# A change to a kernel

A Trainium2 kernel in raw Bass. Each change is traced through the code before it is run; then its result is given, and at the end why.

## The inputs

From the reference program:

~~~python
D_MODEL = 1024
BATCH = 1
SEQ = 1024
DEPTH = 1
DEC_BATCH = 1
DEC_SEQ = 64
PAST_LEN = 128
CHUNK = 64
N_META = 16
N_HEADS = 4
HEAD_K = 64
HEAD_V = 128
RET_K = N_HEADS * HEAD_K
RET_V = N_HEADS * HEAD_V
GLA_K = N_HEADS * HEAD_K
GLA_V = N_HEADS * HEAD_V
GLA_RANK = 16
GATE_NORM = 16.0
ROPE_BASE = 10000.0
N_GROUPS = 4
EXPERTS_PER_GROUP = 8
N_EXPERTS = N_GROUPS * EXPERTS_PER_GROUP
TOP_K_INNER = 2
D_EXPERT = 512
MOE_BLOCK = 128
NORM_EPS = 1e-6
PROJ_SIZES = (RET_K, RET_K, RET_V, RET_V, GLA_K, GLA_K, GLA_V, GLA_V, GLA_RANK, D_MODEL, D_MODEL)
D_PROJ = 2 * (2 * RET_K + 2 * RET_V) + GLA_RANK + 2 * D_MODEL
kernel_name = "hybrid_retention_gla_hiermoe_stream_step"
_drawn_inputs = setup_inputs
def setup_inputs(seed: int = 0) -> dict:
    key = jax.random.key(seed)
    ks = jax.random.split(key, 22)
    f32 = jnp.float32
    nrm = lambda k, shape, scale: jax.random.normal(k, shape, f32) * scale
    st = (DEPTH, DEC_BATCH, N_HEADS, HEAD_K, HEAD_V)
    return {
        "x_prompt": nrm(ks[0], (BATCH, SEQ, D_MODEL), 1.0),
        "x_sample": nrm(ks[1], (DEC_BATCH, DEC_SEQ, D_MODEL), 1.0),
        "state_ret": nrm(ks[2], st, 0.5),
        "state_gla": nrm(ks[3], st, 0.5),
        "meta_tokens": nrm(ks[4], (N_META, D_MODEL), 1.0),
        "g_mix": 1.0 + nrm(ks[5], (DEPTH, D_MODEL), 0.01),
        "w_in": nrm(ks[6], (DEPTH, D_MODEL, D_PROJ), D_MODEL ** -0.5),
        "w_gla_gk2": nrm(ks[7], (DEPTH, GLA_RANK, GLA_K), GLA_RANK ** -0.5),
        "b_gla_gk": nrm(ks[8], (DEPTH, GLA_K), 0.1),
        "g_gla_norm": 1.0 + nrm(ks[9], (DEPTH, HEAD_V), 0.01),
        "w_br_ret": nrm(ks[10], (DEPTH, RET_V, D_MODEL), RET_V ** -0.5),
        "w_br_gla": nrm(ks[11], (DEPTH, GLA_V, D_MODEL), GLA_V ** -0.5),
        "w_out": nrm(ks[12], (DEPTH, D_MODEL, D_MODEL), D_MODEL ** -0.5),
        "g_ffn": 1.0 + nrm(ks[13], (DEPTH, D_MODEL), 0.01),
        "w_router_group": nrm(ks[14], (DEPTH, D_MODEL, N_GROUPS), D_MODEL ** -0.5),
        "b_router_group": nrm(ks[15], (DEPTH, N_GROUPS), 0.01),
        "w_router_expert": nrm(ks[16], (DEPTH, D_MODEL, N_EXPERTS), D_MODEL ** -0.5),
        "b_router_expert": nrm(ks[17], (DEPTH, N_EXPERTS), 0.01),
        "w_exp_gate": nrm(ks[18], (DEPTH, N_EXPERTS, D_MODEL, D_EXPERT), D_MODEL ** -0.5),
        "w_exp_up": nrm(ks[19], (DEPTH, N_EXPERTS, D_MODEL, D_EXPERT), D_MODEL ** -0.5),
        "w_exp_down": nrm(ks[20], (DEPTH, N_EXPERTS, D_EXPERT, D_MODEL), D_EXPERT ** -0.5),
        "g_final": 1.0 + nrm(ks[21], (D_MODEL,), 0.01),
    }
def setup_inputs(seed=0):
    import zlib
    import numpy as np
    out = dict(_drawn_inputs(seed))
    spreads = {}
    factors = {'state_gla': 64.0,
     'g_mix': 3.242,
     'g_gla_norm': 6.138,
     'g_ffn': 8.362,
     'b_router_group': 47.153,
     'b_router_expert': 5.828,
     'g_final': 29.98}
    for name, (base, spread) in spreads.items():
        noise = np.random.default_rng([zlib.crc32(name.encode()), seed]).standard_normal(out[name].shape)
        drawn = base * np.exp(spread * noise) if base else spread * noise
        out[name] = __import__('jax').numpy.asarray(drawn.astype(out[name].dtype))
    for name, factor in factors.items():
        out[name] = (out[name] * factor).astype(out[name].dtype)
    return out
~~~

## The kernel

This version passes the check below. Parts that the changes do not touch are left out, as marked.

~~~python
from contextlib import ExitStack
import numpy as np
import concourse.bass as bass
from concourse import mybir
ALU = mybir.AluOpType
ACT = mybir.ActivationFunctionType
AX = mybir.AxisListType
F32 = mybir.dt.float32
F32R = mybir.dt.float32r
I32 = mybir.dt.int32
U32 = mybir.dt.uint32
P = 128
D = 1024
DC = D // P
CHUNK = 64
N_META = 16
SEQ = 1024
DEC_SEQ = 64
PAST_LEN = 128
HEADS = 4
HK = 64
# ... lines 22 to 25 left out
ROWS = DEC_SEQ + CHUNK + SEQ
FIRST_META = DEC_SEQ + CHUNK - N_META
TILES = ROWS // P
TPS = 3
SUPER = TILES // TPS
# ... lines 31 to 34 left out
RET_ITEMS = HEADS * TPS
# ... lines 36 to 45 left out
EXPERTS = GROUPS * PER_GROUP
DE = 512
EC = DE // P
TB = 96
PAIRS = 2 * (N_META + SEQ + DEC_SEQ)
MAX_BLOCKS = PAIRS // TB + EXPERTS
MAX_PER_EXPERT = -(-(PAIRS // 2) // TB)
LIST = (MAX_BLOCKS + 1) * TB
DUMP = LIST
EP = 6
EPC = 2048
BIG = 1e30
SEED = 4
C_IDENT, C_DMAT, C_TRI, C_LOW = 0, 128, 128 + HEADS * 128, 256 + HEADS * 128
C_KDEC = C_LOW + 128
C_QDEC = C_KDEC + 2 * HEADS
C_IND = C_QDEC + HEADS
# ... lines 63 to 69 stand in the diff
C_TRI32I = C_TRI32 + EXPERTS
C_IOTAB = C_TRI32I + EXPERTS
# ... lines 72 to 74 left out
def shape_constants():
# ... lines 76 to 88 left out
    c[:, C_LOW:C_LOW + P] = r[:, None] < r[None, :]
    c[:CHUNK, C_IND] = 1
    c[CHUNK:, C_IND + 1] = 1
    row = np.arange(TILES)[None, :] * P + r[:, None]
    valid = (row < DEC_SEQ) | (row >= FIRST_META)
# ... lines 94 to 101 stand in the diff
    e = np.arange(EXPERTS)
    c[:EXPERTS, C_TRI32:C_TRI32 + EXPERTS] = (e[:, None] < e[None, :]) * float(TB)
    c[:EXPERTS, C_TRI32I:C_TRI32I + EXPERTS] = e[:, None] <= e[None, :]
    c[:, C_IOTAB:C_IOTAB + 64] = np.arange(64)
    pos = np.where(row < DEC_SEQ, PAST_LEN + row, row - DEC_SEQ - CHUNK).astype(np.float32)
    inv = (ROPE_BASE ** (-2.0 * np.arange(HK // 2) / HK)).astype(np.float32)
    ang = (pos[:, :, None] * inv).astype(np.float64)
    rot = np.concatenate([np.cos(ang), -np.sin(ang), np.sin(ang)], axis=-1)
# ... lines 110 to 124 stand in the diff
        limit = 229344
        place = [base]
        def at(name, shape, dt=F32):
            size = 4 * int(np.prod(shape[1:]))
            t = nc.alloc_sbuf_tensor_at(name, list(shape), dt, offset=place[0])
            place[0] += -(-size // 32) * 32
            assert place[0] <= limit, (name, place[0])
            return t
        def sem(name):
            return ctx.enter_context(nc.semaphore(name))
# ... lines 135 to 139 left out
        oT_at = place[0]
        oT = [at(f"oT{i}", [P, NHB, TOK], F32R) for i in range(2)]
        oT_end = place[0]
        h2T = at("h2T", [P, TPS * D])
        place[0] = oT_end
# ... lines 145 to 150 stand in the diff
        gffn = at("gffn", [P, D])
        ggla = at("ggla", [P, HV])
# ... lines 153 to 174 left out
        place[0] = z_at
# ... lines 176 to 181 left out
        place[0] = z_at
        mz = at("mz", [P, 3, TOK])
        assert place[0] <= z_end
        place[0] = z_end
# ... lines 186 to 191 left out
        place[0] = keep_base
        est = [at(f"est{i}", [P, EPC]) for i in range(EP)]
        assert place[0] <= oT_end
        place[0] = oT_end
        whi = [at(f"whi{i}", [P, EPC], F32R) for i in range(EP)]
        wlo = [at(f"wlo{i}", [P, EPC], F32R) for i in range(EP)]
        gX = at("gX", [TB, D])
        xT = [at(f"xT{i}", [P, DC, TB], F32R) for i in range(2)]
        sgate = at("sgate", [TB, DE])
# ... lines 201 to 214 stand in the diff
        gmask = at("gmask", [P, TILES, EXPERTS])
        pen = at("pen", [P, TILES, EXPERTS])
# ... lines 217 to 225 left out
        ex = at("ex", [P, TILES])
        den = at("den", [P, TILES])
        g1 = at("g1", [P, TILES])
        g2 = at("g2", [P, TILES])
        oh = [at(f"oh{k}", [P, TILES, EXPERTS]) for k in range(2)]
        both = at("both", [P, TILES, EXPERTS])
        runs = at("runs", [P, TILES + 1, EXPERTS])
        ones = at("ones", [P, P])
# ... lines 234 to 238 left out
        bcmp = at("bcmp", [EXPERTS, 64])
        pstart = at("pstart", [P, EXPERTS])
# ... lines 241 to 254 stand in the diff
        ps = ctx.enter_context(nc.psum_tensor("ps", [P, 8, 512], F32))
        ident = cst[:, C_IDENT:C_IDENT + P]
# ... lines 257 to 315 left out
        log_mm = sem("log_mm")
        log_add = sem("log_add")
# ... lines 318 to 323 stand in the diff
        block = part.enter_context(nc.Block())
        def tot(s, per, n):
            return s * per + (SEED + n)
        V = slice(2 * HK, 2 * HK + HV)
        G = slice(2 * HK + HV, HW)
# ... lines 329 to 343 left out
        def _(sp):
            sp.dma_start(cst[:], consts).then_inc(cst_in, 16)
            for j in range(TPS):
                sp.dma_start(H[j][:], x_all[j]).then_inc(x_in[j], 16)
            for dst_, src_ in ((gmix[:], g_mix.partition_broadcast(P)), (gffn[:], g_ffn.partition_broadcast(P)),
# ... lines 349 to 354 stand in the diff
                    sp.wait_ge(w_lo, SEED + r - STAGE + 1)
                sp.dma_start(stage[r % STAGE][:], wmix[r]).then_inc(w_in[r % STAGE], 16)
            with sp.Fori(0, SUPER) as s:
                for r in range(AHEAD, NP_SB + AHEAD):
                    if r == PIECE0[W_Z]:
                        sp.wait_ge(n2_h, s * TPS + SEED)
                        for j in range(TPS):
                            rows = x_all[bass.ds(s * TPS + j, 1)].rearrange("o p d -> p (o d)")
                            sp.wait_ge(x2_st[j], s * 16 + 16)
                            sp.dma_start(XR[j][:], rows).then_inc(xr_in[j], 16)
                        sp.wait_ge(n1_tr, tot(s, TPS, TPS))
                        sp.wait_ge(n2_tr, s * TPS + SEED)
                        for j in range(TPS):
                            rows = x_all[bass.ds(s * TPS + (TPS + j), 1)].rearrange("o p d -> p (o d)")
                            sp.wait_ge(h2_st[j], s * 16 + 16)
                            sp.dma_start(H[j][:], rows).then_inc(x_in[j], 16)
                    sp.wait_ge(w_lo, s * NP_SB + (SEED + r - STAGE + 1))
                    sp.dma_start(stage[r % STAGE][:], wmix[r % NP_SB]).then_inc(w_in[r % STAGE], 16)
            sp.wait_ge(s_upd, SUPER * ITEMS + SEED)
# ... lines 374 to 382 stand in the diff
                act.wait_ge(x_in[j], s_ * 16 + 16)
                if not first:
# ... lines 385 to 388 left out
                act.activation(scr, H[j][:], ACT.Square, accum_out=ssq[:, j:j + 1]).then_inc(n1_sum, 1)
# ... lines 390 to 406 left out
            for k_, sm_ in ((SEED, p_cp), (SEED, silu), (SEED, qkT_cp), (SEED, z_sig), (SEED, og_act), (SEED, n2_sum),
                            (SEED, oT_hi), (SEED, mT_hi), (SEED, w_hi), (SEED, hT_hi), (SEED, gate_cp), (SEED, gate_l), (SEED, dec_e)):
                act.sem_inc(sm_, k_)
# ... lines 410 to 416 left out
            with act.Fori(0, SUPER) as s:
                splits = split_hi(W_HEAD + 1, s)
                next(splits)
                for i in range(ITEMS + 5):
                    if i < ITEMS:
# ... lines 422 to 424 left out
                        act.activation(pS[:, i % 4, :], ps[:, i % 2, 0:HW], ACT.Copy).then_inc(p_cp, 1)
                        act.wait_ge(p_cp, tot(s, ITEMS, i + 1))
                        act.activation(pS[:, i % 4, G], pS[:, i % 4, G], ACT.Silu).then_inc(silu, 1)
                    if 1 <= i <= ITEMS:
# ... lines 429 to 433 left out
                        act.activation(qT(k, 0, n), ps[0:HK, B_T, 0:n], ACT.Copy,
                                       scale=1.0 if k < RET_ITEMS else HK ** -0.5).then_inc(qkT_cp, 1)
# ... lines 436 to 442 left out
                    if RET_ITEMS + 3 <= i <= ITEMS + 2:
# ... lines 444 to 446 left out
                        act.activation(sq, ps[:, B_O, 0:HV], ACT.Square,
                                       accum_out=mv[:, k % 2, 1:2]).then_inc(stat, 1)
                    if i in (RET_ITEMS - 1, ITEMS - 1):
                        m = 0 if i < RET_ITEMS else 1
                        act.wait_ge(s_upd, tot(s, ITEMS, i - 1))
                        act.dma_start(raw_out[bass.ds(s * 2 + m, 1)].rearrange("o k h v -> k (o h v)"),
                                      RAW[:, :, :].rearrange("k h v -> k (h v)")).then_inc(raw_st, 16)
                    if i >= 5:
                        k = i - 5
                        act.wait_ge(o_tr, tot(s, ITEMS, k + 1))
                        act.activation(oT[0][:, k // TPS, (k % TPS) * P:(k % TPS + 1) * P],
                                       ps[:, B_OT, 0:P], ACT.Copy).then_inc(oT_hi, 1)
                    if i == 0:
                        act.wait_ge(glr_mm, s + (SEED + 1))
                        act.activation(glrT[0:RANK, :], ps[0:RANK, B_G, 0:TOK], ACT.Copy).then_inc(glr_cp, 1)
# ... lines 462 to 465 left out
                    if i == 2:
                        act.wait_ge(gate_mm, s * 2 + (SEED + 2))
                        act.activation(la[:, 2, :], ps[:, B_G, 0:256], ACT.Copy).then_inc(gate_cp, 1)
# ... lines 469 to 472 left out
                        act.activation(gaf, gaf, ACT.Exp, scale=-1.0).then_inc(gate_l, 1)
# ... lines 474 to 488 left out
                def mt_evac(d):
                    act.wait_ge(m_sum, tot(s, DC, d + 1))
                    act.activation(mT[0][:, d, :], mz[:, 2, :], ACT.Copy).then_inc(mT_hi, 1)
# ... lines 492 to 513 left out
                for j in range(TPS):
# ... lines 515 to 517 left out
                    act.activation(scr, XR[j][:], ACT.Square, accum_out=ssq[:, 3 + j:4 + j]).then_inc(n2_sum, 1)
# ... lines 519 to 523 left out
                for j in range(TPS):
                    act.wait_ge(n2_tr, tot(s, TPS, j + 1))
# ... lines 526 to 532 stand in the diff
        def _(pool):
            def rms(j, col, total, out_sem, in_sem, value):
                pool.wait_ge(in_sem, value)
                pool.tensor_tensor(vn[:, col:col + 1], ssq[:, col:col + 1], half[:, 3:4], ALU.add)\
# ... lines 537 to 548 left out
            for sm_ in (kd_done, sgn_pool, rstd, m_sum, n2_rstd):
                pool.sem_inc(sm_, SEED)
            for j in range(TPS):
                rms(j, j, None, n1_rstd, n1_sum, j + 1)
            with pool.Fori(0, SUPER) as s:
                pool.sem_clear(pool_step)
                step[0] = 0
                for i in range(ITEMS + 4):
                    if i < ITEMS:
                        h = i // TPS
                        if i < RET_ITEMS:
                            pool.wait_ge(tr_u, s * ITEMS + (SEED + i - 1))
                            pool.wait_ge(rot, s * RET_ITEMS + (SEED + i + 1))
                            for c in range(2):
                                f = C_KDEC + c * HEADS + h
                                ins = pool.tensor_tensor(kd[:, i % 2, c, :], qk[:, i % 2, HK:2 * HK],
                                                         cst[:, f:f + 1].to_broadcast([P, HK]), ALU.mult)
                            ins.then_inc(kd_done, 1)
                        else:
                            pool.wait_ge(silu, tot(s, ITEMS, i + 1))
                            pool.tensor_tensor(pS[:, i % 4, G], pS[:, i % 4, G], ggla[:], ALU.mult).then_inc(sgn_pool, 1)
# ... lines 570 to 580 left out
                for d in range(DC):
                    pool.wait_ge(m_part, tot(s, DC, d + 1))
                    pool.wait_ge(mT_lo, s * DC + (SEED + d))
                    pool.tensor_tensor(mz[:, 2, :], mz[:, 0, :], mz[:, 1, :], ALU.add).then_inc(m_sum, 1)
# ... lines 585 to 589 left out
        def _(vec):
            step = [0]
            def mark(ins):
                step[0] += 1
                ins.then_inc(vec_step, 1)
                return step[0]
# ... lines 596 to 599 left out
            def hT_lo_part(j, s_):
                for g in range(2):
                    vec.wait_ge(hT_hi, s_ * (2 * TPS) + (SEED + 2 * j + g + 1))
                    o = (slice(None), slice(4 * g, 4 * g + 4), slice(j * P, (j + 1) * P))
                    vec.tensor_tensor(hT[1][o], ps[:, GB[j] + g, :].rearrange("p (c t) -> p c t", c=4),
                                      hT[0][o].bitcast(F32), ALU.subtract).then_inc(hT_lo, 1)
            def split_lo(w, s):
                for q in range(PIECES[w]):
# ... lines 608 to 610 left out
                    vec.tensor_tensor(whl[w % 2][1][o], stage[r % STAGE][:], whl[w % 2][0][o].bitcast(F32),
                                      ALU.subtract).then_inc(w_lo, 1)
                    yield
            vec.wait_ge(cst_in, 16 * 8)
            for sm_ in (w_lo, rot, sT_cp, s_upd, t_vec, oT_lo, m_part, mT_lo, x2_add, n2_h, log_add, hT_lo):
                vec.sem_inc(sm_, SEED)
            for w_, n_ in ((gmix, D), (gffn, D), (ggla, HV)):
                vec.tensor_scalar(w_[:], w_[:], float(n_) ** 0.5, None, ALU.mult).then_inc(g_scaled, 1)
# ... lines 619 to 630 left out
            with vec.Fori(0, SUPER) as s:
# ... lines 632 to 635 left out
                for i in range(ITEMS + 5):
                    if i < ITEMS:
                        h, j = i // TPS, i % TPS
                        if i < RET_ITEMS:
# ... lines 640 to 653 left out
                            vec.tensor_tensor(qk[:, i % 2, :], qk[:, i % 2, :], rt[:], ALU.add).then_inc(rot, 1)
                        else:
# ... lines 656 to 661 left out
                            for c in range(2):
                                r = slice(c * CHUNK, (c + 1) * CHUNK)
                                ins = vec.tensor_tensor(kd[r, i % 2, c, :], pS[r, i % 4, HK:2 * HK],
                                                        edec[r, j, hh:hh + HK], ALU.mult)
                            ins.then_inc(kd_done, 1)
                    if 1 <= i <= ITEMS:
# ... lines 668 to 674 left out
                        for c in range(2):
                            u = ps[0:HK, B_U, c * HV:(c + 1) * HV]
                            if j == 0 and c == 0:
                                if h % HEADS == 0:
                                    vec.wait_ge(raw_st, s * 32 + (16 + h // HEADS * 16))
# ... lines 680 to 692 left out
                            ins = vec.scalar_tensor_tensor(nxt, cur, dec, u, ALU.mult, ALU.add)
# ... lines 694 to 696 left out
                            vec.wait_ge(vec_step, mark(ins))
                            cur = nxt
                            if j == 0:
                                nxt = SW[:, k % 4, 0, :]
                                vec.wait_ge(vec_step, mark(vec.tensor_scalar(nxt, cur, keep[:], None, ALU.mult)))
# ... lines 702 to 709 left out
                    if 3 <= i <= ITEMS + 2:
# ... lines 711 to 713 left out
                        if k < RET_ITEMS:
                            hh = k // TPS
                            vec.wait_ge(vec_step, mark(vec.tensor_scalar(
                                ob[:], ps[:, B_O, 0:HV], cst[:, C_QDEC + hh:C_QDEC + hh + 1], None, ALU.mult)))
                            vec.wait_ge(vec_step, mark(vec.tensor_tensor(ob[:], ob[:], ps[:, B_O, HV:2 * HV], ALU.add)))
# ... lines 719 to 791 left out
                for j in range(TPS):
                    vec.wait_ge(log_mm, tot(s, TPS, j + 1))
                    vec.tensor_tensor(logits[:, bass.ds(s * TPS + j, 1), 0:36].rearrange("p o n -> p (o n)"),
                                      ps[:, j % 2, 0:36], rb[:], ALU.add).then_inc(log_add, 1)
# ... lines 796 to 826 left out
        def _(pe):
# ... lines 828 to 838 left out
            for sm_ in (tr_u, o_mm, o_tr, n1_tr, n2_tr, log_mm, proj, zr_mm, glr_mm, gate_mm, dec_mm, out_mm, score):
                pe.sem_inc(sm_, SEED)
            for sm_ in (*x2_st, *h2_st, raw_st):
                pe.sem_inc(sm_, 16)
# ... lines 843 to 845 left out
            with pe.Fori(0, SUPER) as s:
# ... lines 847 to 854 left out
                for i in range(ITEMS + 5):
# ... lines 856 to 888 left out
                    if 3 <= i <= ITEMS + 2:
# ... lines 890 to 897 left out
                        else:
                            pe.sem_inc(pe_seen, 1)
# ... lines 900 to 984 left out
        r_in = sem("r_in")
        r_vec = sem("r_vec")
# ... lines 987 to 1006 stand in the diff
            pool.wait_ge(r_ready, 7)
            for t in range(TILES):
                for k in range(2):
                    pool.indirect_dma_start(out=list_dram, out_offset=bass.IndirectOffsetOnAxis(ap=dst[:, k, t:t + 1], axis=0),
                                            in_=tokid[:, t, k, :], in_offset=None).then_inc(l_st, 16)
            pool.wait_ge(l_st, 16 * 2 * TILES)
        @block2.vector
        def _(vec):
            n = [0]
            def link(ins):
                n[0] += 1
                ins.then_inc(r_vec, 1)
                vec.wait_ge(r_vec, n[0])
            def mark(ins):
                n[0] += 1
                ins.then_inc(r_vec, 1)
            def by_tile(ap):
                return ap.unsqueeze(1).to_broadcast([P, TILES, EXPERTS])
            def by_expert(ap, e=EXPERTS):
# ... lines 1026 to 1032 stand in the diff
            for t in range(TILES):
                mark(vec.max_index(gi8[:, t, :], gm8[:, t, :], logits[:, t, 32:40]))
            vec.wait_ge(r_vec, n[0])
            link(vec.tensor_copy(gif[:], gi8[:, :, 0]))
            link(vec.tensor_tensor(gmask[:], by_tile(cst3(C_GRP, EXPERTS)), by_expert(gif[:]), ALU.is_equal))
            mark(vec.tensor_scalar(pen[:], gmask[:], BIG, -BIG, ALU.mult, ALU.add))
# ... lines 1039 to 1047 left out
            vec.tensor_tensor(dd[:], em8[:, :, 1], em8[:, :, 0], ALU.subtract).then_inc(r_ready, 1)
# ... lines 1049 to 1053 left out
            for t in range(TILES):
                ins = vec.tensor_tensor(runs[:, t + 1, :], runs[:, t, :], both[:, t, :], ALU.add)
                if t < TILES - 1:
                    link(ins)
            ins.then_inc(r_ready, 1)
# ... lines 1059 to 1062 left out
            vec.tensor_scalar(nbb[:], ones[0:EXPERTS, :], nbc[:], None, ALU.mult).then_inc(r_ready, 1)
# ... lines 1064 to 1066 left out
            vec.tensor_scalar(bcmp[:], cst[0:EXPERTS, C_IOTAB:C_IOTAB + 64], bend[:], None, ALU.is_ge)\
               .then_inc(r_ready, 1)
            link(vec.tensor_tensor(rank[:], ps[:, 0, 0:TILES * EXPERTS].rearrange("p (t e) -> p t e", t=TILES),
                                   by_tile(pstart[:]), ALU.add))
            for k in range(2):
                link(vec.tensor_tensor(pick[:], oh[k][:], rank[:], ALU.mult))
                link(vec.tensor_reduce(dstf[:, k, :], pick[:], AX.X, ALU.add))
            link(vec.tensor_tensor(dstf[:], dstf[:], cst3(C_DUMP, 2 * TILES).rearrange("p (k t) -> p k t", k=2), ALU.add))
            vec.wait_ge(r_mm, 3)
# ... lines 1076 to 1097 stand in the diff
            pe.matmul(ps[0:EXPERTS, 3, 0:1], cst[0:EXPERTS, C_TRI32I:C_TRI32I + EXPERTS], nbc[:], start=True, stop=True)\
              .then_inc(r_mm, 1)
# ... lines 1100 to 1109 stand in the diff
        pool_seen = sem("pool_seen")
        gx_in = sem("gx_in")
# ... lines 1112 to 1119 left out
        y_act = sem("y_act")
        y_vec = sem("y_vec")
        y_st = sem("y_st")
        part.close()
        block3 = part.enter_context(nc.Block())
# ... lines 1125 to 1151 stand in the diff
            def rows_of(b, first=False):
                if not first:
                    pool.wait_ge(gx_in, b * 16)
                pool.dma_start(tix[:], list_dram[bass.ds(b * TB, TB)]).then_inc(tix_in, 16)
            def gather(b, first=False):
                pool.wait_ge(tix_in, b * 16 + 16)
                if not first:
                    pool.wait_ge(gx_tr, b)
                pool.sem_inc(pool_seen, 1)
                pool.indirect_dma_start(out=gX[:], out_offset=None, in_=h2_dram,
                                        in_offset=bass.IndirectOffsetOnAxis(ap=tix[:, 0:1], axis=0)).then_inc(gx_in, 16)
# ... lines 1163 to 1174 stand in the diff
            for b in range(3):
                rows_of(b, b == 0)
# ... lines 1177 to 1188 left out
            pool.wait_ge(tix_in, nb * 16 + 16)
        @block3.scalar
# ... lines 1191 to 1200 stand in the diff
                    act.wait_ge(e_used[3], b)
                for g in range(2):
                    act.activation(xT[0][:, 4 * g:4 * g + 4, :],
# ... lines 1204 to 1211 stand in the diff
                    act.wait_ge(hid_v, b)
                act.activation(sgate[:], ps[0:TB, 0, :], ACT.Silu).then_inc(e_silu, 1)
                if not last:
                    hi(b + 1, 1)
                    hi(b + 1, 2)
                    hi(b + 1, 3)
# ... lines 1218 to 1220 left out
                if not first:
                    y_out(b - 1)
                act.wait_ge(hid_tr, b + 1)
                act.activation(hidT[0][:], ps[:, 4, 0:EC * TB].rearrange("p (c t) -> p c t", c=EC), ACT.Copy)\
                   .then_inc(hidT_hi, 1)
                if not last:
# ... lines 1227 to 1234 stand in the diff
            body(last, last=True)
            y_out(last)
        @block3.vector
# ... lines 1238 to 1245 stand in the diff
                    vec.tensor_tensor(xT[1][:, 4 * g:4 * g + 4, :],
                                      ps[:, 2 + g, 0:4 * TB].rearrange("p (c t) -> p c t", c=4),
# ... lines 1248 to 1255 stand in the diff
                    lo(b + 1, 2)
                vec.wait_ge(e_silu, b + 1)
                vec.wait_ge(e_used[3], b + 1)
                if not first:
                    vec.wait_ge(hid_tr, b)
                vec.tensor_tensor(hid[:], sgate[:], ps[0:TB, 1, :], ALU.mult).then_inc(hid_v, 1)
# ... lines 1262 to 1265 left out
                lo(b, 5)
                if not first:
                    y_out(b - 1)
                vec.wait_ge(hidT_hi, b + 1)
                vec.tensor_tensor(hidT[1][:], ps[:, 4, 0:EC * TB].rearrange("p (c t) -> p c t", c=EC),
# ... lines 1271 to 1279 stand in the diff
            body(last, last=True)
            y_out(last)
        @block3.tensor
        def _(pe):
# ... lines 1284 to 1297 left out
            def gate_up(b, first):
                pe.wait_ge(xT_lo, b * 2 + 2)
                for m, bank_read in ((0, e_silu), (1, hid_v)):
                    if not first:
                        pe.wait_ge(bank_read, b)
                    for h in range(2):
                        q = 2 * m + h
                        pe.wait_ge(e_lo[q], b + 1)
# ... lines 1306 to 1309 left out
                        ins.then_inc(e_used[q], 1)
            def down(b, first=False):
                pe.wait_ge(hidT_lo, b + 1)
                if not first:
                    pe.wait_ge(y_act, b)
                    pe.wait_ge(y_vec, b)
                for h in range(2):
                    pe.wait_ge(e_lo[4 + h], b + 1)
# ... lines 1318 to 1323 left out
                    ins.then_inc(e_used[4 + h], 1)
# ... lines 1325 to 1343 left out
                hid_transposes(b + 1)
            gate_up(last, False)
# ... lines 1346 to 1377 stand in the diff
                pool.wait_ge(c_sum, t + 1)
                pool.tensor_tensor(cq[:, TILES + t:TILES + t + 1], cq[:, t:t + 1], half[:, 3:4], ALU.add)\
                    .then_inc(c_pool, 1)
                pool.wait_ge(c_pool, t + 1)
                pool.tensor_tensor(cq[:, 2 * TILES + t:2 * TILES + t + 1], cq[:, TILES + t:TILES + t + 1], half[:, 0:1],
# ... lines 1383 to 1423 stand in the diff
            w_exp_gate, w_exp_up, w_exp_down, g_final):
    f = np.float32
    x_all = np.zeros((TILES + TPS, P, D), f)
    rows = x_all.reshape(-1, D)
    rows[0:DEC_SEQ] = x_sample[0]
# ... lines 1429 to 1482 left out
~~~

## The check

Each version is built for the chip and then run in the instruction-level simulator with its race detector on. The run must end, and the outputs must be finite and agree with the reference within bounds. A version can fail by a data race, a semaphore race, a deadlock, NaN or inf, wrong values, a read of memory that it has not written, or a refusal by the build. The simulator fills memory that was never written with NaN and refuses most reads of bytes that still belong to an earlier tile.

## Change 1, to the kernel above

~~~diff
--- before.py
+++ after.py
@@ -63,7 +63,7 @@
 C_VALID = C_IND + 2
 C_DUMP = C_VALID + TILES
 C_TOKID = C_DUMP + 2 * TILES
-C_IOTA = C_TOKID + 4 * TILES
+C_IOTA = C_TOKID + TILES
 C_GRP = C_IOTA + EXPERTS
 C_STEP = C_GRP + EXPERTS
 C_TRI32 = C_STEP + MAX_PER_EXPERT
@@ -94,8 +94,7 @@
     c[:, C_VALID:C_VALID + TILES] = valid
     for k in range(2):
         c[:, C_DUMP + k * TILES:C_DUMP + (k + 1) * TILES] = np.where(valid, 0, DUMP + 2 * r[:, None] + k)
-    pair = 2 * row[:, :, None] + np.arange(2)
-    c[:, C_TOKID:C_TOKID + 4 * TILES] = np.stack([pair // 2, pair], axis=-1).reshape(P, -1)
+    c[:, C_TOKID:C_TOKID + TILES] = row
     c[:, C_IOTA:C_IOTA + EXPERTS] = np.arange(EXPERTS)
     c[:, C_GRP:C_GRP + EXPERTS] = np.arange(EXPERTS) // PER_GROUP
     c[:, C_STEP:C_STEP + MAX_PER_EXPERT] = np.arange(MAX_PER_EXPERT) * TB
@@ -110,15 +109,14 @@
     c[:, C_ROT:] = rot.reshape(P, TILES * ROT)
     return c
 def empty_list():
-    s = np.zeros((LIST + 2 * P, 2), np.int32)
-    s[:, 1] = 2 * ROWS + np.arange(LIST + 2 * P) % TB
+    s = np.zeros((LIST + 2 * P, 3), np.int32)
+    s[:, 1] = ROWS + np.arange(LIST + 2 * P) % TB
     return s
 def build(nc, x_all, states, consts, list_init, g_mix, g_ffn, g_final, g_gla, wmix, gk2, w_router, b_router, wexp,
           y_all, raw_out, fin_out):
-    x2_dram = nc.dram_tensor("x2_scratch", (TILES, P, D), F32).ap()
+    x2_dram = nc.dram_tensor("x2_scratch", (ROWS + TB, D), F32).ap()
     h2_dram = nc.dram_tensor("h2_scratch", (ROWS, D), F32).ap()
-    list_dram = nc.dram_tensor("pair_list", (LIST + 2 * P, 2), I32).ap()
-    yb_dram = nc.dram_tensor("expert_out", (2 * ROWS + TB, D), F32).ap()
+    list_dram = nc.dram_tensor("pair_list", (LIST + 2 * P, 3), I32).ap()
     with ExitStack() as ctx:
         arena = ctx.enter_context(nc.sbuf_tensor("arena", [P, (229344 - 16512) // 4], F32))
         base = 16512
@@ -145,6 +143,7 @@
         mT = [at(f"mT{i}", [P, DC, TOK], F32R) for i in range(2)]
         stage = [at(f"stage{i}", [P, PIECE]) for i in range(STAGE)]
         whl = [[at(f"w{i}{j}", [P, 3 * PIECE], F32R) for j in range(2)] for i in range(2)]
+        h_at = place[0]
         H = [at(f"H{j}", [P, D]) for j in range(TPS)]
         XR = [at(f"XR{j}", [P, D]) for j in range(TPS)]
         gmix = at("gmix", [P, D])
@@ -201,14 +200,13 @@
         hid = at("hid", [TB, DE])
         hidT = [at(f"hidT{i}", [P, EC, TB], F32R) for i in range(2)]
         yS = at("yS", [TB, D])
-        tix = at("tix", [TB, 2], I32)
-        pix = at("pix", [TB, 2], I32)
+        tix = at("tix", [TB, 3], I32)
+        pix = at("pix", [TB, 3], I32)
         gfin = at("gfin", [P, D])
-        wvec = at("wvec", [P, 2, TILES])
         dst = at("dst", [P, 2, TILES], I32)
         meta = at("meta", [1, 72], I32)
         moe_end = place[0]
-        place[0] = oT_end
+        place[0] = oT_end + 4 * EPC * (EP + 1)
         gm8 = at("gm8", [P, TILES, 8])
         gi8 = at("gi8", [P, TILES, 8], U32)
         gif = at("gif", [P, TILES])
@@ -241,14 +239,14 @@
         rank = at("rank", [P, TILES, EXPERTS])
         pick = at("pick", [P, TILES, EXPERTS])
         dstf = at("dstf", [P, 2, TILES])
-        tokid = at("tokid", [P, TILES, 2, 2], I32)
+        tokid = at("tokid", [P, TILES, 2, 3], I32)
         metaf = at("metaf", [1, 72])
+        assert place[0] <= h_at
         assert place[0] <= oT_end + 4 * 2 * EP * EPC
         place[0] = moe_end
         place[0] = keep_base
-        cx = [at(f"cx{i}", [P, D]) for i in range(3)]
-        cy = [at(f"cy{i}", [P, 2 * D]) for i in range(3)]
-        co = [at(f"co{i}", [P, D]) for i in range(3)]
+        cx = [at(f"cx{i}", [P, D]) for i in range(TILES)]
+        co = [at(f"co{i}", [P, D]) for i in range(TILES)]
         cq = at("cq", [P, 3 * TILES])
         cscr = at("cscr", [P, D])
         assert place[0] <= oT_end + 4 * 2 * EP * EPC
@@ -318,6 +316,8 @@
         x2_st = [sem(f"x2_st{j}") for j in range(TPS)]
         h2_st = [sem(f"h2_st{j}") for j in range(TPS)]
         raw_st = sem("raw_st")
+        l_init = sem("l_init")
+        x2_pad = sem("x2_pad")
         fin_st = sem("fin_st")
         cst3 = lambda c, n: cst[:, c:c + n]
         part = ExitStack()
@@ -349,6 +349,8 @@
                                (ggla[:], g_gla.partition_broadcast(P)), (rb[:], b_router.partition_broadcast(P)),
                                (gk2s[:], gk2), (wr[:], w_router), (S0[:], states)):
                 sp.dma_start(dst_, src_).then_inc(cst_in, 16)
+            sp.dma_start(list_dram, list_init).then_inc(l_init, 16)
+            sp.dma_start(x2_dram[ROWS:ROWS + TB], x_all[TILES][0:TB]).then_inc(x2_pad, 16)
             AHEAD = PIECE0[W_HEAD + 1]
             for r in range(AHEAD):
                 if r >= STAGE:
@@ -374,9 +376,6 @@
             sp.dma_start(fin_out, S0[:]).then_inc(fin_st, 16)
             sp.wait_ge(fin_st, 16)
             sp.wait_ge(raw_st, 16 * (2 * SUPER + 1))
-            for j in range(TPS):
-                sp.wait_ge(x2_st[j], 16 * (SUPER + 1))
-                sp.wait_ge(h2_st[j], 16 * (SUPER + 1))
         @block.scalar
         def _(act):
             def rms_sum(j, s_, first):
@@ -526,7 +525,7 @@
                     act.activation(h2T[:, j * D:(j + 1) * D],
                                    ps[:, GB[j]:GB[j] + 2, :].rearrange("p b n -> p (b n)"), ACT.Copy).then_inc(n2_cp, 1)
                 for j in range(TPS):
-                    act.dma_start(x2_dram[bass.ds(s * TPS + j, 1)].rearrange("o p d -> p (o d)"), XR[j][:])\
+                    act.dma_start(x2_dram[bass.ds((s * TPS + j) * P, P)], XR[j][:])\
                        .then_inc(x2_st[j], 16)
                     act.dma_start(h2_dram[bass.ds((s * TPS + j) * P, P)], H[j][:]).then_inc(h2_st[j], 16)
         @block.gpsimd
@@ -987,20 +986,45 @@
         r_exp = sem("r_exp")
         r_ready = sem("r_ready")
         r_mm = sem("r_mm")
-        l_init = sem("l_init")
         l_st = sem("l_st")
+        e_in = [sem(f"e_in{q}") for q in range(EP)]
+        e_hi = [sem(f"e_hi{q}") for q in range(EP)]
+        e_lo = [sem(f"e_lo{q}") for q in range(EP)]
+        e_used = [sem(f"e_used{q}") for q in range(EP)]
         part.close()
         block2 = part.enter_context(nc.Block())
+        def e_load(sp, b, q, first=False):
+            e = sp.value_load(meta[0:1, bass.ds(b, 1)], min_val=0, max_val=EXPERTS - 1)
+            rows = wexp[bass.ds(e, 1), q].rearrange("o p n -> p (o n)")
+            if not first:
+                sp.wait_ge(e_lo[q], b)
+            sp.dma_start(est[q][:], rows).then_inc(e_in[q], 16)
+        def e_split_hi(act, b, q, first=False):
+            act.wait_ge(e_in[q], b * 16 + 16)
+            if not first:
+                act.wait_ge(e_used[q], b)
+            act.activation(whi[q][:], est[q][:], ACT.Copy).then_inc(e_hi[q], 1)
+        def e_split_lo(vec, b, q):
+            vec.wait_ge(e_hi[q], b + 1)
+            vec.tensor_tensor(wlo[q][:], est[q][:], whi[q][:].bitcast(F32), ALU.subtract).then_inc(e_lo[q], 1)
         @block2.sync
         def _(sp):
+            sp.wait_ge(r_ready, 6)
+            for q in range(4):
+                e_load(sp, 0, q, True)
+            for j in range(TPS):
+                sp.wait_ge(x2_st[j], 16 * (SUPER + 1))
+                sp.wait_ge(h2_st[j], 16 * (SUPER + 1))
+            sp.wait_ge(x2_pad, 16)
             sp.dma_start(gfin[:], g_final.partition_broadcast(P)).then_inc(r_in, 16)
-            sp.dma_start(list_dram, list_init).then_inc(l_init, 16)
             sp.wait_ge(r_in, 16)
         @block2.scalar
         def _(act):
             act.wait_ge(r_ready, 2)
             act.activation(gex[:], ngm[:], ACT.Exp).then_inc(r_exp, 1)
             act.activation(ex[:], dd[:], ACT.Exp).then_inc(r_exp, 1)
+            for q in range(4):
+                e_split_hi(act, 0, q, True)
         @block2.gpsimd
         def _(pool):
             pool.wait_ge(l_init, 16)
@@ -1026,7 +1050,9 @@
                 return ap.unsqueeze(2).to_broadcast([P, TILES, e])
             vec.memset(ones[:], 1.0).then_inc(r_ready, 1)
             mark(vec.memset(runs[:, 0, :], 0.0))
-            mark(vec.tensor_copy(tokid[:].rearrange("p t k c -> p (t k c)"), cst3(C_TOKID, 4 * TILES)))
+            for k in range(2):
+                for c in range(2):
+                    mark(vec.tensor_copy(tokid[:, :, k, c], cst3(C_TOKID, TILES)))
             for t in range(TILES):
                 mark(vec.max(gm8[:, t, :], logits[:, t, 32:40]))
             vec.wait_ge(r_vec, n[0])
@@ -1076,22 +1102,23 @@
             link(vec.tensor_scalar(metaf[:, 0:64], ps[0:1, 4, 0:64], float(EXPERTS - 1), None, ALU.min))
             link(vec.tensor_tensor(metaf[:, 64:72], ps[0:1, 5, 0:8], cst[0:1, C_IOTAB:C_IOTAB + 8], ALU.subtract))
             vec.tensor_copy(meta[:], metaf[:]).then_inc(r_ready, 1)
-            vec.tensor_copy(dst[:], dstf[:]).then_inc(r_ready, 1)
+            mark(vec.tensor_copy(dst[:], dstf[:]))
             vec.wait_ge(r_exp, 2)
             mark(vec.tensor_reduce(gsum[:], gex[:], AX.X, ALU.add))
             link(vec.tensor_scalar(den[:], ex[:], 1.0, None, ALU.add))
             mark(vec.reciprocal(pg[:], gsum[:]))
             link(vec.reciprocal(g1[:], den[:]))
             link(vec.tensor_tensor(g1[:], g1[:], pg[:], ALU.mult))
-            mark(vec.tensor_copy(wvec[:, 0, :], g1[:]))
-            link(vec.tensor_tensor(wvec[:, 1, :], g1[:], ex[:], ALU.mult))
+            mark(vec.tensor_copy(tokid[:, :, 0, 2].bitcast(F32), g1[:]))
+            link(vec.tensor_tensor(tokid[:, :, 1, 2].bitcast(F32), g1[:], ex[:], ALU.mult))
+            vec.sem_inc(r_ready, 1)
+            e_split_lo(vec, 0, 0)
         @block2.tensor
         def _(pe):
             pe.wait_ge(r_ready, 3)
-            for t in range(TILES):
-                o = slice(t * EXPERTS, (t + 1) * EXPERTS)
-                pe.matmul(ps[:, 0, o], cst3(C_LOW, P), both[:, t, :], start=True, stop=False)
-                pe.matmul(ps[:, 0, o], ones[:], runs[:, t, :], start=False, stop=True)
+            o = slice(0, TILES * EXPERTS)
+            pe.matmul(ps[:, 0, o], cst3(C_LOW, P), both[:].rearrange("p t e -> p (t e)"), start=True, stop=False)
+            pe.matmul(ps[:, 0, o], ones[:], runs[:, 0:TILES, :].rearrange("p t e -> p (t e)"), start=False, stop=True)
             pe.matmul(ps[0:EXPERTS, 1, 0:1], runs[:, TILES, :], ones[:, 0:1], start=True, stop=True).then_inc(r_mm, 1)
             pe.wait_ge(r_ready, 4)
             pe.matmul(ps[:, 2, 0:EXPERTS], nbb[:], cst[0:EXPERTS, C_TRI32:C_TRI32 + EXPERTS], start=True, stop=True)
@@ -1100,10 +1127,6 @@
             pe.wait_ge(r_ready, 5)
             pe.matmul(ps[0:1, 4, 0:64], ones[0:EXPERTS, 0:1], bcmp[:], start=True, stop=True)
             pe.matmul(ps[0:1, 5, 0:8], nbc[:], ones[0:EXPERTS, 0:8], start=True, stop=True).then_inc(r_mm, 1)
-        e_in = [sem(f"e_in{q}") for q in range(EP)]
-        e_hi = [sem(f"e_hi{q}") for q in range(EP)]
-        e_lo = [sem(f"e_lo{q}") for q in range(EP)]
-        e_used = [sem(f"e_used{q}") for q in range(EP)]
         tix_in = sem("tix_in")
         pix_in = sem("pix_in")
         y_free = sem("y_free")
@@ -1125,27 +1148,19 @@
         def blocks_of(eng, less=0):
             return eng.value_load(meta[0:1, 64 + less:65 + less], min_val=PAIRS // TB - less,
                                   max_val=MAX_BLOCKS - less)
-        def head_pieces():
-            return [(0, q) for q in range(4)] + [(1, 0)]
         def body_pieces(b, last=False):
             ahead = [] if last else [(b + 1, q) for q in (1, 2, 3)]
             return ahead + [(b, 4), (b, 5)] + ([] if last else [(b + 2, 0)])
         @block3.sync
         def _(sp):
             last = blocks_of(sp, 1)
-            def load(b, q, first=False):
-                e = sp.value_load(meta[0:1, bass.ds(b, 1)], min_val=0, max_val=EXPERTS - 1)
-                rows = wexp[bass.ds(e, 1), q].rearrange("o p n -> p (o n)")
-                if not first:
-                    sp.wait_ge(e_lo[q], b)
-                sp.dma_start(est[q][:], rows).then_inc(e_in[q], 16)
-            for b, q in head_pieces() + body_pieces(0):
-                load(b, q, b == 0)
+            for b, q in [(1, 0)] + body_pieces(0):
+                e_load(sp, b, q, b == 0)
             with sp.Fori(1, last) as b:
                 for c, q in body_pieces(b):
-                    load(c, q)
+                    e_load(sp, c, q)
             for c, q in body_pieces(last, True):
-                load(c, q)
+                e_load(sp, c, q)
         @block3.gpsimd
         def _(pool):
             nb, last, second_last, third_last = (blocks_of(pool, n) for n in range(4))
@@ -1163,12 +1178,11 @@
             def pairs_of(b):
                 pool.dma_start(pix[:], list_dram[bass.ds(b * TB, TB)]).then_inc(pix_in, 16)
             def scatter(b):
-                pool.wait_ge(pix_in, b * 16 + 16)
                 pool.wait_ge(y_act, b + 1)
                 pool.wait_ge(y_vec, b + 1)
                 pool.sem_inc(pool_seen, 1)
-                pool.indirect_dma_start(out=yb_dram, out_offset=bass.IndirectOffsetOnAxis(ap=pix[:, 1:2], axis=0),
-                                        in_=yS[:], in_offset=None).then_inc(y_st, 16)
+                pool.indirect_dma_start(out=x2_dram, out_offset=bass.IndirectOffsetOnAxis(ap=pix[:, 1:2], axis=0),
+                                        in_=yS[:], in_offset=None, compute_op=ALU.add).then_inc(y_st, 16)
             def stored(b):
                 pool.wait_ge(y_st, b * 16 + 16)
                 pool.sem_inc(y_free, 1)
@@ -1191,10 +1205,7 @@
         def _(act):
             last = blocks_of(act, 1)
             def hi(b, q, first=False):
-                act.wait_ge(e_in[q], b * 16 + 16)
-                if not first:
-                    act.wait_ge(e_used[q], b)
-                act.activation(whi[q][:], est[q][:], ACT.Copy).then_inc(e_hi[q], 1)
+                e_split_hi(act, b, q, first)
             def x_hi(b, first=False):
                 act.wait_ge(gx_tr, b + 1)
                 if not first:
@@ -1204,8 +1215,9 @@
                                    ps[:, 2 + g, 0:4 * TB].rearrange("p (c t) -> p c t", c=4), ACT.Copy).then_inc(xT_hi, 1)
             def y_out(b):
                 act.wait_ge(e_used[5], b + 1)
+                act.wait_ge(pix_in, b * 16 + 16)
                 act.wait_ge(y_free, b + SEED)
-                act.activation(yS[:, 0:512], ps[0:TB, 5, :], ACT.Copy).then_inc(y_act, 1)
+                act.activation(yS[:, 0:512], ps[0:TB, 5, :], ACT.Copy, scale=pix[:, 2:3].bitcast(F32)).then_inc(y_act, 1)
             def body(b, first=False, last=False):
                 act.wait_ge(e_used[1], b + 1)
                 if not first:
@@ -1227,8 +1239,7 @@
                     hi(b + 2, 0)
             act.sem_inc(y_free, SEED)
             x_hi(0, True)
-            for b, q in head_pieces():
-                hi(b, q, b == 0)
+            hi(1, 0)
             body(0, first=True)
             with act.Fori(1, last) as b:
                 body(b)
@@ -1238,8 +1249,7 @@
         def _(vec):
             last = blocks_of(vec, 1)
             def lo(b, q):
-                vec.wait_ge(e_hi[q], b + 1)
-                vec.tensor_tensor(wlo[q][:], est[q][:], whi[q][:].bitcast(F32), ALU.subtract).then_inc(e_lo[q], 1)
+                e_split_lo(vec, b, q)
             def x_lo(b):
                 for g in range(2):
                     vec.wait_ge(xT_hi, b * 2 + (g + 1))
@@ -1248,8 +1258,10 @@
                                       xT[0][:, 4 * g:4 * g + 4, :].bitcast(F32), ALU.subtract).then_inc(xT_lo, 1)
             def y_out(b):
                 vec.wait_ge(e_used[5], b + 1)
+                vec.wait_ge(pix_in, b * 16 + 16)
                 vec.wait_ge(y_free, b + SEED)
-                vec.tensor_copy(yS[:, 512:1024], ps[0:TB, 6, :]).then_inc(y_vec, 1)
+                vec.tensor_scalar(yS[:, 512:1024], ps[0:TB, 6, :], pix[:, 2:3].bitcast(F32), None, ALU.mult)\
+                   .then_inc(y_vec, 1)
             def body(b, first=False, last=False):
                 if not last:
                     lo(b + 1, 1)
@@ -1271,9 +1283,11 @@
                                   hidT[0][:].bitcast(F32), ALU.subtract).then_inc(hidT_lo, 1)
                 if not last:
                     lo(b + 2, 0)
+            lo(0, 1)
+            lo(0, 2)
             x_lo(0)
-            for b, q in head_pieces():
-                lo(b, q)
+            lo(0, 3)
+            lo(1, 0)
             body(0, first=True)
             with vec.Fori(1, last) as b:
                 body(b)
@@ -1346,32 +1360,18 @@
             down(second_last)
             hid_transposes(last)
             down(last)
-        RING = 3
-        c_x = [sem(f"c_x{i}") for i in range(RING)]
-        c_y = [sem(f"c_y{i}") for i in range(RING)]
-        c_zero = sem("c_zero")
-        c_vec = sem("c_vec")
-        c_add = sem("c_add")
+        c_x = [sem(f"c_x{t}") for t in range(TILES)]
         c_sum = sem("c_sum")
         c_pool = sem("c_pool")
         c_rstd = sem("c_rstd")
         c_out = sem("c_out")
-        c_st = [sem(f"c_st{i}") for i in range(RING)]
+        c_st = sem("c_st")
         part.close()
         block4 = part.enter_context(nc.Block())
         @block4.sync
         def _(sp):
             for t in range(TILES):
-                if t >= RING:
-                    sp.wait_ge(c_out, t - RING + 1)
-                sp.dma_start(cx[t % RING][:], x2_dram[t]).then_inc(c_x[t % RING], 16)
-                rows = yb_dram[2 * P * t:2 * P * (t + 1)].rearrange("(p k) d -> p (k d)", k=2)
-                if t == 0:
-                    sp.wait_ge(c_zero, 1)
-                    sp.dma_start(cy[0][0:DEC_SEQ, :], rows[0:DEC_SEQ]).then_inc(c_y[0], 16)
-                    sp.dma_start(cy[0][FIRST_META:P, :], rows[FIRST_META:P]).then_inc(c_y[0], 16)
-                else:
-                    sp.dma_start(cy[t % RING][:], rows).then_inc(c_y[t % RING], 16)
+                sp.dma_start(cx[t][:], x2_dram[t * P:(t + 1) * P]).then_inc(c_x[t], 16)
         @block4.gpsimd
         def _(pool):
             for t in range(TILES):
@@ -1383,41 +1383,28 @@
                                    ALU.pow).then_inc(c_rstd, 1)
         @block4.scalar
         def _(act):
+            def store(t):
+                act.wait_ge(c_out, t + 1)
+                act.dma_start(y_all[t], co[t][:]).then_inc(c_st, 16)
             for t in range(TILES):
-                act.wait_ge(c_add, t + 1)
+                act.wait_ge(c_x[t], 16)
                 if t:
                     act.wait_ge(c_sum, t)
-                act.activation(cscr[:], cx[t % RING][:], ACT.Square, accum_out=cq[:, t:t + 1]).then_inc(c_sum, 1)
-                if t:
-                    act.wait_ge(c_out, t)
-                    act.dma_start(y_all[t - 1], co[(t - 1) % RING][:]).then_inc(c_st[(t - 1) % RING], 16)
-            act.wait_ge(c_out, TILES)
-            act.dma_start(y_all[TILES - 1], co[(TILES - 1) % RING][:]).then_inc(c_st[(TILES - 1) % RING], 16)
-            for i in range(RING):
-                act.wait_ge(c_st[i], 16 * (TILES // RING))
+                act.activation(cscr[:], cx[t][:], ACT.Square, accum_out=cq[:, t:t + 1]).then_inc(c_sum, 1)
+                if t >= 2:
+                    store(t - 2)
+            store(TILES - 2)
+            store(TILES - 1)
+            act.wait_ge(c_st, 16 * TILES)
         @block4.vector
         def _(vec):
-            def out(t):
-                vec.wait_ge(c_rstd, t + 1)
-                if t >= RING:
-                    vec.wait_ge(c_st[t % RING], 16 * (t // RING))
-                vec.scalar_tensor_tensor(co[t % RING][:], cx[t % RING][:], cq[:, 2 * TILES + t:2 * TILES + t + 1], gfin[:],
-                                         ALU.mult, ALU.mult).then_inc(c_out, 1)
-            vec.memset(cy[0][:], 0.0).then_inc(c_zero, 1)
             vec.tensor_scalar(gfin[:], gfin[:], float(D) ** 0.5, None, ALU.mult).then_inc(g_scaled, 1)
             vec.wait_ge(g_scaled, 4)
             for t in range(TILES):
-                i = t % RING
-                vec.wait_ge(c_x[i], 16 * (t // RING + 1))
-                vec.wait_ge(c_y[i], 16 * (t // RING + 1 + (1 if i == 0 else 0)))
-                vec.scalar_tensor_tensor(cx[i][:], cy[i][:, 0:D], wvec[:, 0, t:t + 1], cx[i][:], ALU.mult, ALU.add)\
-                   .then_inc(c_vec, 1)
-                vec.wait_ge(c_vec, t + 1)
-                vec.scalar_tensor_tensor(cx[i][:], cy[i][:, D:2 * D], wvec[:, 1, t:t + 1], cx[i][:], ALU.mult, ALU.add)\
-                   .then_inc(c_add, 1)
-                if t:
-                    out(t - 1)
-            out(TILES - 1)
+                vec.wait_ge(c_x[t], 16)
+                vec.wait_ge(c_rstd, t + 1)
+                vec.scalar_tensor_tensor(co[t][:], cx[t][:], cq[:, 2 * TILES + t:2 * TILES + t + 1], gfin[:],
+                                         ALU.mult, ALU.mult).then_inc(c_out, 1)
         part.close()
 def lay_out(x_prompt, x_sample, state_ret, state_gla, meta_tokens, g_mix, w_in, w_gla_gk2, b_gla_gk, g_gla_norm,
             w_br_ret, w_br_gla, w_out, g_ffn, w_router_group, b_router_group, w_router_expert, b_router_expert,
~~~

### Trace

1. The hunks, in order.
- C_TOKID narrows from 36 to 9 columns and holds `row`.
- `empty_list` becomes (LIST+256, 3), with dummies ROWS + i % 96. `x2_dram` becomes (ROWS+TB, D); `yb_dram` goes.
- `h_at` is recorded. tix and pix get 3 columns; wvec goes. Routing tiles move to oT_end + 4*EPC*7. tokid gets a third column, and an assert on `h_at` is added.
- cx and co become 9 tiles each; cy goes.
- l_init and x2_pad are issued in block 1. The x2_st/h2_st waits move to block 2.
- Expert pieces 0 to 3 of block 0 are loaded and their high parts split off in block 2, with the low part of piece 0 only; the e_* semaphores are created earlier.
- The rank matmuls merge.
- Weights travel in the list; scatter becomes an accumulate into x2. Block 4 loses the combine.

2. Constants and list. TILES = (64+64+1024)/128 = 9, so `c[:, C_TOKID:C_TOKID + TILES] = row` is 128×9 into 9 columns. Later offsets derive from each other. A list row is (token, target, weight bits); unused rows hold token 0, target 1152 + i%96 and weight bits 0, which is 0.0. The largest target is 1247 and x2 has 1248 rows.

3. Are pad rows of x2 written before an accumulate reads them? `sp.dma_start(x2_dram[ROWS:ROWS + TB], x_all[TILES][0:TB])` copies 96×1024. x_all has 12 tiles, starts as zeros, and the last real row is 1151. Sync waits `x2_pad` 16 in block 2, ahead of block 3. Rows 0 to 1151 come from XR, waited by x2_st >= 64: 16 from PE's seed plus three stores.

4. Overlays in block 2, bytes from oT_end. whi is 0 to 49152, wlo[0] up to 57344, where routing tiles now begin. So whi[0..3] and wlo[0], the only split outputs of block 2, clear them. est[0..3] lie below oT_end, above keep_base. Routing totals roughly 15 KiB by the visible shapes (oh 2304, both 1152, runs 1280, rank and pick 2304, tokid 224), far below 98304; the other assert names h_at.

5. Stores from H and XR may still be running when block 2 starts. Does anything written early hit them? H begins at h_at, after the routing tiles by the assert. gfin is loaded only after sync's six waits. meta and dst, however, are written by Vector with no such wait. gX starts at 98304; adding gX 4096, xT 6144, sgate 2048, hid 2048, hidT 3072, yS 4096, tix and pix 64, gfin 4096 puts dst at 123968. XR ends at h_at + 24576, so h_at must be at most 99392. mT takes 2*8*384*4 = 24576, and whl four times 3*PIECE. HW is 384, so a head weight is 8*384 = 3072 floats, which suggests PIECE 1024; whl is then 49152 and h_at is 73728 + 4096*STAGE. Any STAGE up to 6 keeps dst clear. STAGE and PIECE are on left-out lines, so this stays a small risk.

6. r_ready on Vector: ones 1, dd 2, runs 3, nbb 4, bcmp 5, meta 6, final `sem_inc` 7. dst is now a `mark`; every later `link` waits the full r_vec count, so dst and both weight columns are complete before the increment. The sequencer-only increment is therefore sound. Pool waits 7 and reads tokid and dst.

7. Does block 2 lock up? Sync needs 6, which Vector reaches before `wait_ge(r_exp, 2)`. Scalar gives both exps at r_ready 2, then waits e_in. Vector's `e_split_lo(vec, 0, 0)` waits e_hi[0], which follows. No cycle.

8. The merged matmul covers 288 columns of bank 0, under 512, with start then stop. runs[:, 0:9] and both are complete at r_ready 3. Each column receives C_LOW times both plus the sum of runs, as the loop gave.

9. Block 3 start. Sync loads (1,0), whose wait is e_lo[0] >= 1, met in block 2; then (1,1..3), each after e_lo[q] 1, and (0,4), (0,5) as first, then (2,0). Vector runs lo(0,1), lo(0,2), x_lo(0), lo(0,3), lo(1,0). Scalar runs x_hi(0), then hi(1,0), which waits e_used[0] >= 1. PE's q = 0 product needs only xT_lo 2 and e_lo[0] 1. x_lo precedes lo(0,3), so it flows. In the middle trips the bodies are unchanged.

10. y_out(b) now waits `pix_in, b * 16 + 16`, and scatter drops that wait. Scatter waits y_act and y_vec b+1, each after a pix_in wait, so pix has landed for the offset read. Both readers finish before scatter(b) starts, so a refill ordered after scatter(b) is ordered after them. Could Pool issue pairs_of(b) too late? y_out(b) already needed y_free b+4, that is, stored(b-1); pairs_of(b) formerly had to precede scatter(b). The exact order is on left-out lines.

11. Accumulating scatter. The Trainium skill's DMA page warns that an index repeated within one accumulating DMA loses additions, and that two accumulates on the same bytes need a semaphore between them. Within one block, a single expert sees each token once, and dummies are i%96 over a 96-aligned block, so indices are unique. Between blocks: scatter(b+1) needs y_act b+2, whose producer waited y_free b+5. SEED gives 4, so b+1 stores are complete, stored(b) included. Accumulate is issued from gpsimd, as that page requires.

12. Operands: `scale=pix[:, 2:3].bitcast(F32)` is a [96,1] fp32 pointer on Scalar with PSUM input; the Vector form likewise. Both start at partition 0. Banks 5 and 6 stay separate. Weights times the unchanged outputs, added into x2, give the old sum.

13. Block 4. Space from keep_base: 18*4096 + 128 + 4096 is about 78 KB, below gfin, which lies 119872 above oT_end. No tile is reused, so old ring waits have no object. Scalar's t = 2 store waits c_out 1; Vector needs c_rstd 1, Pool c_sum 1, already given. The last stores wait 8 and 9, then c_st 144, the full total, so mixed completions do not matter. g_scaled reaches 4 after three earlier increments. No reader of cy or wvec remains in the printed lines.

14. Weighing. No certain fault emerged. The riskiest access is the accumulate into x2, closed by `act.wait_ge(y_free, b + SEED)` before `y_act`; next are dst and meta beside XR stores in flight, dependent on unseen sizes, and the Pool order of pairs_of. The forecast is a pass.

Verdict before the run: it passes the check (chance of passing: 77 in 100).

### Result

The version passed the check.

## Why change 1 passed

A near version failed with a data race:

~~~text
RaceCondition: Single-core race (core 0)
WRITE(tokid_168) without proper synchronization with prior op READ(H0_66) that updates h2_st0 to 64, but this WRITE only waited on h2_st0 >= 48. The prior op is SDMA packets on HWDGE queue of Activation (qActDynamicHW) engines 0,1,2,3,4,5,6,7,8,9,10,11,12,13,14,15 (#19 on engine 0).
[cut]
~~~

From that version to this one:

~~~diff
--- before.py
+++ after.py
@@ -144,4 +144,5 @@
         stage = [at(f"stage{i}", [P, PIECE]) for i in range(STAGE)]
         whl = [[at(f"w{i}{j}", [P, 3 * PIECE], F32R) for j in range(2)] for i in range(2)]
+        h_at = place[0]
         H = [at(f"H{j}", [P, D]) for j in range(TPS)]
         XR = [at(f"XR{j}", [P, D]) for j in range(TPS)]
@@ -206,5 +207,5 @@
         meta = at("meta", [1, 72], I32)
         moe_end = place[0]
-        place[0] = oT_end + 4 * EPC * (EP + 3)
+        place[0] = oT_end + 4 * EPC * (EP + 1)
         gm8 = at("gm8", [P, TILES, 8])
         gi8 = at("gi8", [P, TILES, 8], U32)
@@ -241,4 +242,5 @@
         tokid = at("tokid", [P, TILES, 2, 3], I32)
         metaf = at("metaf", [1, 72])
+        assert place[0] <= h_at
         assert place[0] <= oT_end + 4 * 2 * EP * EPC
         place[0] = moe_end
@@ -373,4 +375,6 @@
             sp.wait_ge(s_upd, SUPER * ITEMS + SEED)
             sp.dma_start(fin_out, S0[:]).then_inc(fin_st, 16)
+            sp.wait_ge(fin_st, 16)
+            sp.wait_ge(raw_st, 16 * (2 * SUPER + 1))
         @block.scalar
         def _(act):
@@ -1009,6 +1013,4 @@
             for q in range(4):
                 e_load(sp, 0, q, True)
-            sp.wait_ge(fin_st, 16)
-            sp.wait_ge(raw_st, 16 * (2 * SUPER + 1))
             for j in range(TPS):
                 sp.wait_ge(x2_st[j], 16 * (SUPER + 1))
@@ -1111,6 +1113,5 @@
             link(vec.tensor_tensor(tokid[:, :, 1, 2].bitcast(F32), g1[:], ex[:], ALU.mult))
             vec.sem_inc(r_ready, 1)
-            for q in range(3):
-                e_split_lo(vec, 0, q)
+            e_split_lo(vec, 0, 0)
         @block2.tensor
         def _(pe):
@@ -1283,4 +1284,6 @@
                 if not last:
                     lo(b + 2, 0)
+            lo(0, 1)
+            lo(0, 2)
             x_lo(0)
             lo(0, 3)
~~~

The weak place is the start of block 2. The change removes block 1's waits on `x2_st` and `h2_st` at `16 * (SUPER + 1)`, 64, and puts them in block 2 on sync, so the last stores may still be reading `H` and `XR` while Vector writes the routing tiles.

The near version shows the failure. It placed those tiles at `oT_end + 4 * EPC * (EP + 3)`, 73728 bytes up, and the message names `WRITE(tokid_168)` against `READ(H0_66)`, a store raising `h2_st0` to 64 where the write had waited only for 48. That 48 equals the last `H` reload wait, `s * 16 + 16` at s = 2.

This version starts them at `(EP + 1)`, 57344 bytes up, and `assert place[0] <= h_at` refuses a build in which they reach `H`. The lower start lies just above `wlo[0]`, so in block 2 Vector splits off the low part of q = 0 only (Scalar still makes the high parts of q = 0 to 3), and `lo(0, 1)` and `lo(0, 2)` run in block 3.

The deciding rule is from the message: a compute engine's write over bytes that a DMA still reads must be ordered after that DMA's completion, here the full count, `h2_st0` at 64. The DMA skill page agrees that only the full increment means the data has landed. The near diff also puts the `fin_st` and `raw_st` waits back into block 1. The printed part of the message names no pair for them; whether `est` overlaps `S0` or `RAW` is on left-out lines.

On a chip. No chip run of this version is shown, and a pass in the simulator leaves that open.

The trace in hindsight. The forecast was right. Steps 4 and 5 decided it: the in-flight stores and the `h_at` assert. Step 4's "roughly 15 KiB by the visible shapes" is false: the printed routing tiles sum to 11744 bytes; the rest is on left-out lines. Step 13's "No tile is reused" is false: `cscr` is rewritten each trip, held by `act.wait_ge(c_sum, t)`.

Step 5's size for `PIECE` was a guess, and it left `STAGE` open. The result settles its doubt about `dst` and `meta` for this run, as it does step 10's about `pairs_of`, whose place is left out. No step asked whether block 2's early `est` loads could meet the `fin_out` and `raw_out` stores; the kept waits on `fin_st` and `raw_st` order them.

To carry over. When waits on outgoing DMAs move past a block boundary, list every tile written before the new wait and check that its bytes stay clear of the buffers those DMAs still read, by an address bound or an assert.
